# A change to a kernel

A Trainium2 kernel in raw Bass. Each change is traced through the code before it is run; then its result is given, and at the end why.

## The inputs

From the reference program:

~~~python
D_MODEL = 1024
BATCH = 1
SEQ = 256
DEPTH = 1
DEC_BATCH = 8
DEC_SEQ = 1
PAST_LEN = 1024
PAGE_SIZE = 128
SSM_EXPAND = 2
D_INNER = SSM_EXPAND * D_MODEL
SSM_HEAD_DIM = 64
SSM_HEADS = D_INNER // SSM_HEAD_DIM
SSM_GROUPS = 4
SSM_HEADS_PER_GROUP = SSM_HEADS // SSM_GROUPS
D_STATE = 128
CONV_WIDTH = 4
CONV_DIM = D_INNER + 2 * SSM_GROUPS * D_STATE
SSD_CHUNK = 128
ATTN_HEAD_DIM = 64
HEADS_PER_DIL_GROUP = 4
DIL_GROUPS = ((128, 1), (512, 4), (2048, 16))
N_ATTN_HEADS = HEADS_PER_DIL_GROUP * len(DIL_GROUPS)
ATTN_WIDTH = N_ATTN_HEADS * ATTN_HEAD_DIM
ATTN_OUT_WIDTH = HEADS_PER_DIL_GROUP * ATTN_HEAD_DIM
PROJ_SIZES = (D_INNER, CONV_DIM, SSM_HEADS, ATTN_WIDTH, ATTN_WIDTH, ATTN_WIDTH, D_MODEL, D_MODEL)
D_IN_PROJ = D_INNER + CONV_DIM + SSM_HEADS + 3 * ATTN_WIDTH + 2 * D_MODEL
N_EXPERTS = 32
TOP_K = 4
D_FF = D_MODEL
SWIGLU_LIMIT = 7.0
SWIGLU_ALPHA = 1.702
MOE_BLOCK = 128
ALPHA = (2.0 * DEPTH) ** 0.25
BETA = (8.0 * DEPTH) ** -0.25
~~~

The reference program's inputs, by name, type and shape:

~~~text
x_prompt: float32 [1, 256, 1024]
x_sample: float32 [8, 1, 1024]
state_ssm: float32 [1, 8, 32, 64, 128]
state_conv: float32 [1, 8, 3, 3072]
cache_kv_w128: float32 [1, 8, 128, 2, 4, 64]
cache_kv_w512: float32 [1, 8, 512, 2, 4, 64]
cache_kv_w2048: float32 [1, 8, 2048, 2, 4, 64]
w_in: float32 [1, 1024, 9504]
conv_w: float32 [1, 4, 3072]
conv_b: float32 [1, 3072]
dt_bias: float32 [1, 32]
a_log: float32 [1, 32]
d_skip: float32 [1, 32]
ssm_norm_g: float32 [1, 2048]
w_out_ssm: float32 [1, 2048, 1024]
w_out_attn: float32 [1, 256, 1024]
w_out: float32 [1, 1024, 1024]
ln1_g: float32 [1, 1024]
ln1_b: float32 [1, 1024]
w_router: float32 [1, 1024, 32]
b_router: float32 [1, 32]
w_gate_up: float32 [1, 32, 1024, 2048]
b_gate_up: float32 [1, 32, 2048]
w_down: float32 [1, 32, 1024, 1024]
b_down: float32 [1, 32, 1024]
ln2_g: float32 [1, 1024]
ln2_b: float32 [1, 1024]
~~~

## The kernel

This version passes the check below. Parts that the changes do not touch are left out, as marked.

~~~python
from contextlib import ExitStack
import numpy as np
import concourse.bass as bass
from concourse import mybir
F32 = mybir.dt.float32
F32R = mybir.dt.float32r
I32 = mybir.dt.int32
U32 = mybir.dt.uint32
ALU = mybir.AluOpType
ACT = mybir.ActivationFunctionType
X = mybir.AxisListType.X
P = 128
D = 1024
KT = D // P
TP, TS = 256, 8
T = TP + TS
INNER, HEADS, HP, NST, GROUPS = 2048, 32, 64, 128, 4
# ... lines 18 to 20 left out
ZT, XT, QT, GT = 16, 24, 18, 16
# ... lines 22 to 34 left out
NE, TOPK, FF = 32, 4, 1024
LIMIT, SW_ALPHA = 7.0, 1.702
BLK = 64
# ... lines 38 to 43 left out
N_SSM, N_ATT, N_OUT = 8, 1, 4
HSN = 2
GU_CH, DN_CH = 4, 2
SLOTS = 6
PAIR = GU_CH + DN_CH
NQ, QW = 4, 32
def bc(ap, shape):
    return ap.broadcast_to(shape)
def build(nc, x_prompt, x_sample, state_ssm, state_conv, cache_kv_w128, cache_kv_w512, cache_kv_w2048, w_in,
# ... lines 53 to 61 left out
    def S(name):
        if name not in sems:
            sems[name] = keep.enter_context(nc.semaphore(name))
        return sems[name]
# ... lines 66 to 68 left out
        def then(self, ins):
            self.n = self.n + 1
            ins.then_inc(self.sem, 1)
            self.eng.wait_ge(self.sem, self.n)
    with keep:
        def sb(stack, name, shape, dt=F32):
            return stack.enter_context(nc.sbuf_tensor(name, shape, dt))
        psum = keep.enter_context(nc.psum_tensor("psum", [P, 8, 512], F32))
        bank = [psum[:, i, :] for i in range(8)]
# ... lines 78 to 87 left out
        def stage(name):
            return S(next(s for s, names in STAGES.items() if name in names))
        def reached(name):
            s, names = next((s, names) for s, names in STAGES.items() if name in names)
            return S(s), names.index(name) + 1
        ident = sb(keep, "ident", [P, P])
        ones = sb(keep, "ones", [P, P])
        later = sb(keep, "later", [P, P])
        iota64 = sb(keep, "iota64", [P, BLK])
# ... lines 97 to 117 left out
        SM, XB = 0, 912
        QK = XB + XT * T
        ZA = QK + QT * T
        SA = ZA + ZT * T
# ... lines 122 to 132 left out
        qkv = place(QK, "qkv", [P, QT, T])
        zz = place(ZA, "zz", [P, ZT, T])
        gates = place(SA, "gates", [P, GT, T])
        xh = place(XX, "xh", [P, KT, T], F32R)
        xl = place(XX + KT * T, "xl", [P, KT, T], F32R)
        stsum = place(QK + 3936, "stsum", [P, XT, TS])
        stprod = place(QK + 4128, "stprod", [P, XT, TS, CW - 1])
        x_tok = place(ZA, "x_tok", [P, 3, D])
        wdt = place(QK + 1024, "wdt", [P, KT, HEADS])
        wdt_h = place(QK + 1280, "wdt_h", [P, KT, HEADS], F32R)
        wdt_l = place(QK + 1536, "wdt_l", [P, KT, HEADS], F32R)
        tail = place(QK, "tail", [11, XT, P])
        cs = place(QK + 12 * T, "cs", [P, XT, 32])
# ... lines 146 to 167 left out
        rstd = place(HA + 6208, "rstd", [P, GROUPS, T])
# ... lines 169 to 179 left out
        qk = place(QK, "qk", [P, 2, 3, 256])
        pj = place(QK + 1536, "pj", [P, TS, 3, QW])
        sown = place(QK + 2304, "sown", [P, 2, 256])
        own_head = place(QK + 2816, "own_head", [P, NQ])
        own_token = place(QK + 2824, "own_token", [P, NQ])
# ... lines 185 to 195 left out
        wmh = place(HA, "wmh", [P, 4, CH])
        wmx = place(XX, "wmx", [P, 2, CH])
        moe = ExitStack()
# ... lines 199 to 209 stand in the diff
        gate = sb(moe, "gate", [P, 3, TOPK])
        gsum = sb(moe, "gsum", [P, 3])
        pick = sb(moe, "pick", [P, 3, TOPK, NE])
        pick2 = sb(moe, "pick2", [P, 3, TOPK, NE])
        mask = sb(moe, "mask", [P, 3, NE])
        gm = sb(moe, "gm", [P, 3, NE])
        gmT = sb(moe, "gmT", [NE, T])
        strict = sb(moe, "strict", [P, P])
# ... lines 218 to 220 left out
        spare64 = sb(moe, "spare64", [P, NE])
        first64 = sb(moe, "first64", [P, NE])
        fold = sb(moe, "fold", [P, NE])
        lpart = sb(moe, "lpart", [P, T])
# ... lines 225 to 230 stand in the diff
        tab = sb(moe, "tab", [1, MAX_BLK + 5], I32)
        lnst = sb(moe, "lnst", [P, 3, 16])
        oneh = sb(moe, "oneh", [P, 3, BLK])
        ohg = sb(moe, "ohg", [P, 3, 2, BLK])
# ... lines 235 to 238 left out
        gsam = sb(moe, "gsam", [P, BLK])
# ... lines 240 to 245 left out
        ysamp = sb(moe, "ysamp", [TS, D])
        yjunk = sb(moe, "yjunk", [TS, D])
        sums = sb(moe, "sums", [TS, 8])
        x1T = [xres[:, t, 0:KT * r].rearrange("p (k i) -> p k i", k=KT) for t, r in ((0, P), (1, P), (2, TS))]
        part_cols = (slice(0, P), slice(P + TS, T), slice(P, P + TS))
# ... lines 251 to 282 left out
        def moe_slot(m):
            at = m % SLOTS
            two = (whm[:, 0:2, :], wmh[:, 0:2, :], wmh[:, 2:4, :], wmx[:, :, :], wnat[:, 0:2, :], wnat[:, 2:4, :])[at]
# ... lines 286 to 294 left out
        def _(sp):
# ... lines 296 to 363 left out
            def native(i):
                if i < RING:
                    sp.wait_ge(S("tile_done"), 2 * (N_PROJ - RING + i) + 2)
                else:
                    sp.wait_ge(S("native_used"), i - RING + 1)
                dst = wnat[:, native_slot(i), :]
                if i < N_SSM:
                    pair, half = divmod(i, 2)
# ... lines 372 to 409 left out
            for m in range(10):
                if m == 4:
# ... lines 412 to 414 left out
                    sp.wait_ge(S("native_used"), N_SSM + 1)
                elif m == 5:
                    sp.wait_ge(S("native_used"), N_SSM + 3)
# ... lines 418 to 421 left out
                elif m < 8:
# ... lines 423 to 451 left out
            for t in range(2):
                for half in range(2):
                    cols = slice(512 * half, 512 * half + 512)
                    sp.wait_ge(S("y_ready"), 2 * t + half + 1)
                    sp.dma_start(y_prompt[0, t * P:(t + 1) * P, cols], x1[:, t, cols]).then_inc(S("y_out"), 16)
            sp.wait_ge(S("y_out"), 64)
        @block.gpsimd
        def _(pool):
            own = Chain(pool, "pool_chain")
            g = nc.gpsimd
            g.memset(ones[:, :], 1.0).then_inc(stage("ones_ready"), 1)
            g.memset(step64[:, :], float(BLK)).then_inc(S("pool_z"), 1)
# ... lines 464 to 468 left out
            with nc.allow_non_contiguous_dma(reason="32 words"):
# ... lines 470 to 473 left out
            g.affine_select(out=later[:, :], in_=later[:, :], compare_op=ALU.is_ge, fill=0.0, base=0,
                            pattern=[[1, P]], channel_multiplier=-1).then_inc(S("consts_ready"), 1)
            g.iota(iota64[:, :], [[1, BLK]], base=1, channel_multiplier=0,
                   allow_small_or_imprecise_dtypes=True).then_inc(S("consts_ready"), 1)
            def c_tile(gi):
                pool.wait_ge(S("cexp_done"), gi + 1)
                ct = xbc[:, C0 + gi, P:2 * P].unsqueeze(1)
                g.tensor_tensor(ctile[:, :, :], ctile[:, :, :], bc(ct, [P, HPG, P]), ALU.mult).then_inc(
                    S("ctile_ready"), 1)
            for gi in range(GROUPS):
                c_tile(gi)
            for gi in range(GROUPS):
# ... lines 486 to 489 left out
            pool.wait_ge(S("yz_ready"), GROUPS + 1)
            for blk, base in enumerate((0, P, 0)):
                g.iota(reli[:, blk * P:(blk + 1) * P], [[-1, P]], base=base,
                       channel_multiplier=1).then_inc(S("rel_ready"), 1)
            pool.wait_ge(S("pssm_out"), 16 * GROUPS)
            g.iota(sback[:, :], [[-1, P]], base=P, channel_multiplier=0,
                   allow_small_or_imprecise_dtypes=True).then_inc(S("rel_ready"), 1)
# ... lines 497 to 502 stand in the diff
                    h = gi * HG + hg
                    g.tensor_scalar(pa[:, h, P:3 * P], pa[:, h, P:3 * P], ast[:, 7, 1, h:h + 1], None,
                                    ALU.mult).then_inc(S("pa_ready"), 1)
            for gi, (w, _) in enumerate(DIL):
                if w > TP:
                    dst = prompt_kv[gi][0, 0, 0:w - TP].rearrange("(p a) t h e -> p a (t h e)", p=P)
                    g.dma_start(dst, bc(zero[:, :].unsqueeze(1), [P, (w - TP) // P, 512])).then_inc(
                        S("zeros_out"), 16)
            pool.wait_ge(S("native_used"), N_SSM)
            g.memset(blkbase[:, :], 0.0).then_inc(S("pool_z"), 1)
            g.tensor_tensor(strict[:, :], later[:, :], ident[:, :], ALU.subtract).then_inc(S("ecol_ready"), 1)
            for dst, pattern, base in ((ecol[:, :], [[1, NE]], 0), (spare64[:, :], [[-BLK, NE]], BLK * (NE - 1)),
                                       (first64[:, :], [[BLK, NE]], 1),
                                       (limits[:, :, :].rearrange("p m e -> p (m e)"), [[BLK, TOPK], [0, NE]], BLK)):
                g.iota(dst, pattern, base=base, channel_multiplier=0,
                       allow_small_or_imprecise_dtypes=True).then_inc(S("ecol_ready"), 1)
            for n in range(MAX_OV):
                last = g.memset(ovc[0:1, n, :], float(n))
            last.then_inc(S("ecol_ready"), 1)
            g.iota(tabf[0:1, 0:MAX_BLK + 5], [[1, MAX_BLK + 5]], base=0, channel_multiplier=0,
                   allow_small_or_imprecise_dtypes=True).then_inc(S("ecol_ready"), 1)
# ... lines 524 to 526 left out
            def row_in_block(n, e):
                g.tensor_tensor(sl[:, :], slot[:, :, bass.ds(e, 1)].rearrange("p t e -> p (t e)"),
                                bc(blkbase[:, 0:1], [P, 3]), ALU.subtract).then_inc(S("sl_ready"), 1)
# ... lines 530 to 537 left out
            pool.wait_ge(*reached("slot_ready"))
# ... lines 539 to 544 left out
            with pool.Fori(1, nblk) as b:
# ... lines 546 to 550 left out
                pool.wait_ge(S("oneh_ready"), b + 1)
                row_in_block(b + 1, e2)
            rows_ = x1[0:TS, 2, :]
# ... lines 554 to 557 left out
            own.then(g.tensor_tensor(rows_, rows_, lnp[0:TS, 0, :], ALU.mult))
            g.tensor_tensor(rows_, rows_, lnp[0:TS, 1, :], ALU.add).then_inc(stage("ysamp_done"), 1)
# ... lines 560 to 562 left out
        def _(act):
# ... lines 564 to 601 left out
            def slot(m):
# ... lines 603 to 617 left out
                else:
                    a.activation(gates[:, m - G_AT, :], out, ACT.Sigmoid).then_inc(S("bank_free"), 1)
# ... lines 620 to 625 left out
            def tails_out(half):
                act.wait_ge(S("tail_psum"), 6 * half + 6)
# ... lines 628 to 635 left out
            for u in range(XT // 2):
                slot(2 * u)
                slot(2 * u + 1)
                if u == 0:
# ... lines 640 to 643 left out
                    a.activation(hcol[:, 2:3], hcol[:, 1:2], ACT.Exp).then_inc(S("dt_ln"), 1)
                if u == 1:
                    act.wait_ge(*reached("acum_ready"))
                    a.activation(dts[:, 4, 0:TP], dts[:, 4, 0:TP], ACT.Exp, scale=-1.0).then_inc(S("dt_exp"), 1)
                    a.activation(hcol[:, 4:5], acum[:, 1, P - 1:P], ACT.Exp).then_inc(S("dt_exp"), 1)
                    a.activation(dts[:, 7, 8:16], dts[:, 3, TP:T], ACT.Exp).then_inc(S("dt_exp"), 1)
# ... lines 650 to 671 left out
            def ssd_prepare(it):
# ... lines 673 to 679 left out
                if c == 1:
                    if gi:
                        act.wait_ge(S("ssd_y"), it - 1)
                    a.activation(ctile[:, :, :], lm, ACT.Exp).then_inc(S("cexp_done"), 1)
# ... lines 684 to 688 left out
                a.activation(lm, lm, ACT.Exp, scale=-1.0).then_inc(S("lexp_done"), 1)
# ... lines 690 to 719 left out
            act.wait_ge(S("ssd_y"), 2 * GROUPS)
            act.wait_ge(S("ssd_state"), 2 * GROUPS)
# ... lines 722 to 741 left out
            for gi in range(GROUPS):
                act.wait_ge(S("var_ready"), gi + 1)
                a.activation(rstd[:, gi, :], rstd[:, gi, :], ACT.Sqrt).then_inc(S("std_done"), 1)
            slot(68)
            slot(69)
            act.wait_ge(S("yz_ready"), GROUPS + 1)
# ... lines 748 to 751 left out
            slot(70)
            slot(71)
            act.wait_ge(*reached("qkvs_psum"))
            act.wait_ge(S("pssm_out"), 16 * GROUPS)
# ... lines 756 to 759 left out
            slot(72)
            slot(73)
# ... lines 762 to 781 left out
            for h in range(NH):
                act.wait_ge(S("amax_ready"), h + 1)
                a.activation(pa[:, h, 0:P], pa[:, h, 0:P], ACT.Exp, bias=ast[:, 1, 0, h:h + 1],
                             accum_out=ast[:, 2, 0, h:h + 1])
                a.activation(pa[:, h, P:3 * P], pa[:, h, P:3 * P], ACT.Exp, bias=ast[:, 1, 1, h:h + 1],
# ... lines 787 to 790 left out
            a.activation(ast[:, 5, :, :], ast[:, 5, :, :], ACT.Exp).then_inc(stage("aw_done"), 1)
# ... lines 792 to 810 left out
            a.activation(ss[:, :, :], ss[:, :, :], ACT.Exp).then_inc(stage("sexp_done"), 1)
# ... lines 812 to 814 left out
            a.activation(sst[:, 5, :], sst[:, 5, :], ACT.Exp).then_inc(stage("sw_done"), 1)
            act.wait_ge(*reached("pj_psum"))
            act.wait_ge(*reached("pj_clear"))
            for gi, (_, d) in enumerate(DIL):
# ... lines 819 to 821 left out
                             ACT.Copy).then_inc(S("pj_ready"), 1)
            act.wait_ge(S("oT_ready"), 3)
            act.wait_ge(S("kv_out"), 16 * 12)
            act.dma_start(xres[:, 0:2, :], x_prompt[0].rearrange("(t p) d -> p t d", p=P)).then_inc(S("xres_in"), 16)
# ... lines 826 to 833 stand in the diff
                act.wait_ge(S("var_ready"), GROUPS + nth + 1)
                a.activation(lnst[0:r, t, 14:15], lnst[0:r, t, 14:15], ACT.Sqrt).then_inc(S("std_done"), 1)
            deviation(2, 0)
            deviation(0, 1)
            act.wait_ge(S("x1T_psum"), 1)
            a.activation(x1T[2][:, :, :], bank[5][:, 0:KT * TS].rearrange("p (k i) -> p k i", k=KT), ACT.Copy).then_inc(
                S("x1T_ready"), 1)
            act.wait_ge(S("x1T_psum"), 2)
            a.activation(x1T[0][:, :, :], psum[:, 6:8, :].rearrange("p b (k i) -> p (b k) i", i=P), ACT.Copy).then_inc(
                S("x1T_ready"), 1)
            act.wait_ge(*reached("lpart0_psum"))
            a.activation(lpart[:, 0:P + TS], bank[4][:, 0:P + TS], ACT.Copy).then_inc(S("lpart_ready"), 1)
            deviation(1, 2)
            for half in range(2):
                act.wait_ge(S("x1T_psum"), 3 + half)
                a.activation(x1T[1][:, 4 * half:4 * half + 4, :], bank[half].rearrange("p (k i) -> p k i", i=P),
                             ACT.Copy).then_inc(S("x1T_ready"), 1)
            act.wait_ge(*reached("lpart1_psum"))
            a.activation(lpart[:, P + TS:T], bank[2][:, 0:P], ACT.Copy).then_inc(S("lpart_ready"), 1)
            act.dma_start(lnp[:, 0, :], ln2_g.broadcast_to([P, D])).then_inc(S("ln2_in"), 16)
            act.dma_start(lnp[:, 1, :], ln2_b.broadcast_to([P, D])).then_inc(S("ln2_in"), 16)
            act.wait_ge(*reached("gdiff_ready"))
            a.activation(gate[:, :, :], gate[:, :, :], ACT.Exp).then_inc(stage("gexp_done"), 1)
            act.wait_ge(*reached("gmT_psum"))
            a.activation(gmT[:, :], bank[3][0:NE, 0:T], ACT.Copy).then_inc(stage("gmT_ready"), 1)
            act.wait_ge(*reached("table_ready"))
            nblk = act.value_load(tab[0:1, MAX_BLK + 3:MAX_BLK + 4], min_val=NE, max_val=MAX_BLK)
            def sigmoid(b):
                act.wait_ge(S("gate_in"), b + 1)
# ... lines 863 to 867 left out
            def gate_rows(b):
                act.wait_ge(S("gt_done"), b + 1)
                a.activation(gtok[:, :], bank[2][:, 0:TP], ACT.Copy)
                a.activation(gsam[0:BLK, 0:TS], bank[2][0:BLK, TP:T], ACT.Copy)
                a.activation(gsam[BLK:P, QW:QW + TS], bank[2][BLK:P, TP:T], ACT.Copy).then_inc(S("gt_ready"), 1)
# ... lines 873 to 880 left out
            rows_, s = x1[0:TS, 2, :], sums
            a.activation(yjunk[:, :], rows_, ACT.Copy, scale=ALPHA).then_inc(S("ysamp_ready"), 1)
            act.wait_ge(S("sums_done"), 1)
            for half in range(2):
                a.activation(ysamp[:, 512 * half:512 * half + 512], bank[7][QW * half:QW * half + TS, :],
# ... lines 886 to 889 left out
            own.then(a.activation(s[:, 1:2], s[:, 0:1], ACT.Copy, scale=-1.0 / D))
            own.then(a.activation(yjunk[:, :], rows_, ACT.Square, bias=s[:, 1:2], accum_out=s[:, 3:4]))
            own.then(a.activation(s[:, 3:4], s[:, 3:4], ACT.Copy, scale=1.0 / D, bias=EPS))
# ... lines 893 to 901 left out
        def _(dve):
            v = nc.vector
            own = Chain(dve, "dve_chain")
            for k in range(KT):
                dve.wait_ge(S("xh_done"), k + 1)
                v.tensor_tensor(xl[:, k, :], bank[(k + 4) % 8][:, 0:T], xh[:, k, :].bitcast(F32), ALU.subtract).then_inc(
                    S("xl_done"), 1)
            def low(m):
# ... lines 910 to 912 left out
                v.tensor_tensor(half_of(wlow, m), half_of(wraw, m), high_of(m).bitcast(F32), ALU.subtract).then_inc(
# ... lines 914 to 917 left out
            v.tensor_tensor(wdt_l[:, :, :], wdt[:, :, :], wdt_h[:, :, :].bitcast(F32), ALU.subtract).then_inc(
# ... lines 919 to 930 left out
            own.then(v.tensor_tensor(stprod[:, :, :, :], cs[:, :, 5:29].rearrange("p f (b j) -> p f b j", j=CW - 1),
                                     bc(cs[:, :, 0:CW - 1].unsqueeze(2), [P, XT, TS, CW - 1]), ALU.mult))
# ... lines 933 to 947 left out
            v.tensor_copy(head4[:, :, :], bc(ident[0:HEADS, 0:HEADS].unsqueeze(2), [HEADS, HEADS, 4])).then_inc(
# ... lines 949 to 976 left out
            xs_ = xbc[:, X0:X0 + ZT, TP:T]
# ... lines 978 to 993 left out
            def ssd_scores(it):
# ... lines 995 to 997 left out
                v.tensor_tensor(lm, lm, bc(cbm[:, it % 2, :].unsqueeze(1), [P, HPG, P]), ALU.mult).then_inc(
                    S("scores_ready"), 1)
            def ssd_finish(it):
                gi, c = divmod(it, 2)
                cols = slice(c * P, (c + 1) * P)
# ... lines 1003 to 1059 left out
            dve.wait_ge(S("y_done"), 2 * GROUPS)
            dve.wait_ge(S("bank_free"), Q_AT)
            for i in range(ZT // 2):
                if i == 4:
                    dve.wait_ge(S("ysc_in"), 16)
                    v.tensor_tensor(xs_, ysf[:, :, :], xskip[:, :, :], ALU.add).then_inc(stage("ys_done"), 1)
                    dve.wait_ge(*reached("ys_done"))
                    v.tensor_tensor(zz[:, :, TP:T], zz[:, :, TP:T], xs_, ALU.mult).then_inc(S("yz_ready"), 1)
# ... lines 1068 to 1079 left out
            for gi in range(GROUPS):
                dve.wait_ge(S("std_done"), gi + 1)
# ... lines 1082 to 1135 left out
            def gated_a(pair):
                dve.wait_ge(S("native_used"), 2 * pair + 2)
# ... lines 1138 to 1145 left out
            def query_times_keys(b):
# ... lines 1147 to 1149 left out
                at = 2 * (b % 2)
# ... lines 1151 to 1153 left out
                v.tensor_tensor(pr[:, 0:2, :], keys01[:, :, b, :], bank[at].rearrange("p (g c) -> p g c", g=2), ALU.mult)
                v.tensor_tensor(pr[0:keys[2], 2, :], keys2[0:keys[2], b, :], bank[at + 1][0:keys[2], 0:256],
# ... lines 1156 to 1170 left out
            for gi, (w, d) in enumerate(DIL):
# ... lines 1172 to 1183 left out
            for gi in range(3):
                n = keys[gi]
                part = ss[:, gi * HG:(gi + 1) * HG, 0:n]
                at = bank[4][QW:QW + TS, 0:256] if gi == 2 else bank[4 + gi][0:TS, :]
                last = v.scalar_tensor_tensor(out=part, in0=at.rearrange("b (h j) -> b h j", j=n), scalar=SCALE, in1=part,
# ... lines 1189 to 1191 left out
            v.tensor_tensor(ss[:, :, :], ss[:, :, :], bc(sst[:, 0, :].unsqueeze(2), [TS, NH, P + 1]),
                            ALU.subtract).then_inc(stage("sarg_ready"), 1)
# ... lines 1194 to 1200 left out
            own.then(v.tensor_tensor(ss[:, :, :], ss[:, :, :], bc(sst[:, 7, :].unsqueeze(2), [TS, NH, P + 1]), ALU.mult))
            v.tensor_copy(sst[:, 1, :], sst[:, 7, :]).then_inc(stage("sp_ready"), 1)
            own.then(v.tensor_tensor(selfo[:, :].rearrange("b (h e) -> b h e", e=DH),
                                     vs.rearrange("b (h e) -> b h e", e=DH),
                                     bc(ss[:, :, P:P + 1], [TS, NH, DH]), ALU.mult))
# ... lines 1206 to 1212 left out
            v.tensor_tensor(sown[:, :, :].rearrange("p r (h e) -> p r h e", e=DH),
                            bank[5].rearrange("p (r h e) -> p r h e", r=2, e=DH),
                            bc(own_head[:, :].unsqueeze(1).unsqueeze(3), [P, 2, HG, DH]), ALU.mult).then_inc(
                S("sown_ready"), 1)
            dve.wait_ge(*reached("so_psum"))
            v.tensor_copy(oT[:, :, TP:T], bank[4][:, 0:2 * TS].rearrange("p (f b) -> p f b", b=TS)).then_inc(
                S("oT_ready"), 1)
# ... lines 1220 to 1225 stand in the diff
                ga = gates[:, 2 * pair:2 * pair + 2, :]
                v.tensor_tensor(ga, ga, gb, ALU.add).then_inc(S("merge_done"), 1)
            def statistics(t, nth):
                r = P if t < 2 else TS
                st = lnst[0:r, t, :]
                own.then(v.bn_aggr(st[:, 12:14], st[:, 0:12]))
                v.tensor_scalar(st[:, 14:15], st[:, 13:14], EPS, None, ALU.add).then_inc(S("var_ready"), 1)
            def scaled_rows(t, nth, done):
                r = P if t < 2 else TS
                st = lnst[0:r, t, :]
                for half in range(2):
                    cols = slice(512 * half, 512 * half + 512)
                    xs_ = x1[0:r, t, cols]
                    v.scalar_tensor_tensor(out=xs_, in0=xs_, scalar=st[:, 12:13], in1=lnp[0:r, 0, cols],
                                           op0=ALU.subtract, op1=ALU.mult)
                dve.wait_ge(S("std_done"), GROUPS + nth + 1)
                own.then(v.reciprocal(st[:, 14:15], st[:, 14:15]))
                for half in range(2):
                    cols = slice(512 * half, 512 * half + 512)
                    xs_ = x1[0:r, t, cols]
                    v.scalar_tensor_tensor(out=xs_, in0=xs_, scalar=st[:, 14:15], in1=lnp[0:r, 1, cols],
                                           op0=ALU.mult, op1=ALU.add).then_inc(S(done), 1)
            for z in (x1[:, 2, :], lg[:], ixf[:], gate[:], pick[:], mask[:]):
                last = v.memset(z, 0.0)
            own.then(last)
            v.memset(mx[:], 0.0)
            v.memset(cnt[:, 3, :], 1.0)
# ... lines 1253 to 1260 stand in the diff
                        cols = slice(256 * q, 256 * q + 256)
                        last = v.scalar_tensor_tensor(out=x1[0:r, t, cols], in0=xres[0:r, t, cols], scalar=ALPHA,
                                                      in1=bank[4][QW * q:QW * q + TS, 0:256], op0=ALU.mult, op1=ALU.add)
                    own.then(last)
                for half in range(2):
                    cols = slice(512 * half, 512 * half + 512)
# ... lines 1267 to 1282 stand in the diff
                own.then(v.tensor_tensor(pick[0:r, t, :, :], bc(ecol[0:r, :].unsqueeze(1), [r, TOPK, NE]),
                                         bc(ixf[0:r, t, 0:TOPK].unsqueeze(2), [r, TOPK, NE]), ALU.is_equal))
# ... lines 1285 to 1301 stand in the diff
            own.then(v.tensor_tensor(delta, incl, over_, ALU.subtract))
            own.then(v.scalar_tensor_tensor(out=delta, in0=delta, scalar=float(BLK), in1=spare64[:, :], op0=ALU.mult,
                                            op1=ALU.add))
            own.then(v.scalar_tensor_tensor(out=slot[:, :, :], in0=rank, scalar=float(BLK), in1=each_tile(delta),
                                            op0=ALU.is_ge, op1=ALU.mult))
# ... lines 1307 to 1316 stand in the diff
            own.then(v.tensor_tensor(gate[:, :, :], gate[:, :, :], bc(gsum[:, :].unsqueeze(2), [P, 3, TOPK]), ALU.mult))
            own.then(v.tensor_tensor(pick2[:, :, :, :].rearrange("p t j e -> p (t j) e"),
                                     pick[:, :, :, :].rearrange("p t j e -> p (t j) e"),
                                     bc(gate[:, :, :].rearrange("p t j -> p (t j)").unsqueeze(2), [P, 3 * TOPK, NE]),
# ... lines 1321 to 1326 left out
            own.then(v.tensor_tensor(ovc[:, :, :], ovc[:, :, :], bc(incl[0:1, :].unsqueeze(1), [1, MAX_OV, NE]),
# ... lines 1328 to 1337 left out
            def one_hot(n):
                dve.wait_ge(S("sl_ready"), n + 1)
                dve.wait_ge(S("ohg_ready"), n)
                v.tensor_tensor(oneh[:, :, :], bc(iota64[:, :].unsqueeze(1), [P, 3, BLK]),
                                bc(sl[:, :].unsqueeze(2), [P, 3, BLK]), ALU.is_equal).then_inc(S("oneh_ready"), 1)
            def gated(b):
                dve.wait_ge(S("oneh_ready"), b + 1)
                dve.wait_ge(S("gcol_ready"), b + 1)
                v.tensor_tensor(ohg[:, :, :, :], bc(oneh[:, :, :].unsqueeze(2), [P, 3, 2, BLK]),
                                bc(gcol[:, :].unsqueeze(2).unsqueeze(3), [P, 3, 2, BLK]), ALU.mult).then_inc(
                    S("ohg_ready"), 1)
            def hidden(b):
# ... lines 1350 to 1354 left out
                v.tensor_tensor(hb[:, :].rearrange("p (h f r) -> p h f r", h=2, r=QW),
                                hturn[:, :].rearrange("p (h f r) -> p h f r", h=2, r=QW),
                                bc(bcur[:, :].unsqueeze(1).unsqueeze(3), [P, 2, 2 * KT, QW]), ALU.add).then_inc(
# ... lines 1358 to 1386 left out
            for t in range(2):
                dve.wait_ge(S("sums_done"), 2 + t)
                for half in range(2):
                    cols = slice(512 * half, 512 * half + 512)
                    own.then(v.scalar_tensor_tensor(out=x1[:, t, cols], in0=x1[:, t, cols], scalar=ALPHA,
                                                    in1=bank[3 + 2 * t + half], op0=ALU.mult, op1=ALU.add))
                    last = v.bn_stats(lnst[:, t, 6 * half:6 * half + 6], x1[:, t, cols])
                own.then(last)
                if t == 1:
                    dve.wait_ge(*reached("ystd_ready"))
                    v.reciprocal(sums[:, 5:6], sums[:, 4:5]).then_inc(stage("yrstd_ready"), 1)
# ... lines 1398 to 1400 left out
        def _(pe):
# ... lines 1402 to 1443 left out
            def conv_tails(u):
# ... lines 1445 to 1449 left out
                for f in (2 * u, 2 * u + 1):
                    at = bank[3 + f // 4] if f < 12 else bank[f // 4 - 3]
# ... lines 1452 to 1477 left out
            mm(bank[2][:, 0:HEADS], ones[0:HEADS, :], dts[:, 6, 0:HEADS], start=True, stop=True).then_inc(stage("dt_psum"), 1)
# ... lines 1479 to 1482 left out
            def ssd_prepare(it):
                gi, c = divmod(it, 2)
                cols = slice(c * P, (c + 1) * P)
# ... lines 1486 to 1488 left out
                else:
                    pe.wait_ge(S("consts_ready"), 2)
# ... lines 1491 to 1495 left out
                mm(bank[1][:, P:2 * P], xbc[:, B0 + gi, cols], xbc[:, C0 + gi, cols], start=True, stop=True).then_inc(
# ... lines 1497 to 1527 left out
            def bc_spread(b):
# ... lines 1529 to 1532 left out
                for gi in range(GROUPS):
                    rows_ = slice(QW * gi, QW * gi + QW)
                    one = QW * gi + QW - TS + b
# ... lines 1536 to 1556 left out
            def square_sums(gi):
                pe.wait_ge(S("ysq_sum"), gi + 1)
                mm(bank[gi][:, 0:T], ones[:, :], ysq[:, gi % 2, 0, :], start=True, stop=True).then_inc(S("ss_psum"), 1)
# ... lines 1560 to 1567 left out
            pe.wait_ge(S("var_ready"), GROUPS)
            pe.wait_ge(S("hout_ready"), GROUPS)
# ... lines 1570 to 1589 left out
            def from_ssm(n):
                pair, r = divmod(n, 4)
# ... lines 1592 to 1595 left out
                if r == 0 and pair:
                    pe.wait_ge(S("a_read"), pair)
# ... lines 1598 to 1604 left out
                if r % 2:
                    last.then_inc(S("native_used"), 1)
# ... lines 1607 to 1618 left out
            def weights_times_v(m):
                hg, gi = divmod(m, 3)
                pe.wait_ge(S("pT_ready"), m + 1)
                rows_ = slice(DH * (hg % 2), DH * (hg % 2) + DH)
                cols = slice((hg // 2) * P, (hg // 2) * P + P)
                vcol = slice((hg % 2) * DH, (hg % 2) * DH + DH)
                vt = kvtok[:, :, 6 + 2 * gi + hg // 2, vcol]
                mm(bank[2][rows_, cols], vt[:, 0, :], pT[:, m % 2, 0:P], start=(gi == 0), stop=(gi == 2))
                mm(bank[3][rows_, cols], vt[:, 0, :], pT[:, m % 2, P:2 * P], start=(gi == 0), stop=False)
                mm(bank[3][rows_, cols], vt[:, 1, :], pT[:, m % 2, 2 * P:3 * P], start=False,
                   stop=(gi == 2)).then_inc(S("pv_done"), 1)
            def query_spread(b):
                if b >= 2:
                    pe.wait_ge(S("qk_made"), b - 1)
                one = bc(ident[0:TS, b:b + 1], [TS, P])
                q = qkvs[:, 0:6, :].rearrange("b f c -> b (f c)")
                at = 2 * (b % 2)
                mm(bank[at], one, q[:, 0:512], start=True, stop=True)
                mm(bank[at + 1][:, 0:256], one, q[:, 512:768], start=True, stop=True).then_inc(S("q_psum"), 1)
# ... lines 1638 to 1652 left out
            for n in range(NH + 1):
                if n == 4:
                    pe.wait_ge(S("qk_done"), TS)
                    pe.wait_ge(S("score_read"), NH)
                    for h in range(NH):
                        gi, hg = divmod(h, HG)
                        k = keys[gi]
                        at = bank[4][QW:QW + TS, hg * k:hg * k + k] if gi == 2 else bank[4 + gi][0:TS, hg * k:hg * k + k]
                        last = (mm if gi == 2 else tr)(at, stok[0:k, h, :], ident[0:k, 0:k])
# ... lines 1662 to 1691 left out
                    last = mm(bank[4][:, TS * f + NQ * r:TS * f + NQ * r + NQ], sown[:, r, f * P:(f + 1) * P],
                              own_token[:, :], start=False, stop=(r == 1))
            last.then_inc(stage("so_psum"), 1)
            def native_rows(i):
# ... lines 1696 to 1701 stand in the diff
                if m == 6:
                    pe.wait_ge(S("a_read"), 4)
                for a_ in range(2):
                    last = mm(bank[m][:, 0:T], w[:, a_, m * P:(m + 1) * P], oT[:, a_, :], start=(a_ == 0),
                              stop=(a_ == 1))
# ... lines 1707 to 1709 left out
            w = [native_rows(N_SSM + N_ATT + j) for j in range(N_OUT)]
            for k in range(KT):
                for q in range(NQ):
                    last = mm(bank[4][QW * q:QW * q + TS, 0:256], gates[:, k, TP:T], w[k // 2][:, k % 2, 256 * q:256 * q + 256],
                              start=(k == 0), stop=(k == KT - 1))
            last.then_inc(S("mix_psum"), 1)
            def turn_rows(t, ks):
                r = P if t < 2 else TS
                for k in ks:
                    at = (bank[6 + k // 4][:, (k % 4) * P:(k % 4 + 1) * P], bank[k // 4][:, (k % 4) * P:(k % 4 + 1) * P],
# ... lines 1720 to 1740 stand in the diff
                for q in range(NQ):
                    last = mm(at[QW * q:QW * q + QW, cols], wr[:, 4 * i + q, :], x1T[t][:, 4 * i + q, :], start=(i == 0),
                              stop=(i == 1))
                return last
            def logits_sum(t):
                at = (bank[5][:, P:P + NE], bank[3][:, 0:NE], bank[5][0:TS, P + NE:P + 2 * NE])[t]
# ... lines 1747 to 1761 stand in the diff
            for i in range(2):
                pe.wait_ge(S("x1T_ready"), 3 + i)
                last = logits_part(1, i)
# ... lines 1765 to 1784 stand in the diff
                        mm(bank[3 + 2 * t + half], gmT[:, t * P:(t + 1) * P], bdn[:, 512 * half:512 * half + 512],
                           start=True, stop=False)
                mm(bank[7][0:BLK, :], zero[:, 0:BLK], zero[:, :], start=True, stop=False)
                for half in range(2):
                    mm(bank[7][QW * half:QW * half + TS, :], gmT[:, TP:T], bdn[:, 512 * half:512 * half + 512],
                       start=False, stop=False)
            def gather(n):
                pe.wait_ge(S("oneh_ready"), n + 1)
                for h in range(2):
                    for t in range(3):
                        for q in range(NQ):
                            src = x1[:, t, :].rearrange("p (j q i a) -> p q j a i", q=NQ, i=QW, a=2)[:, q, :, :, :]
                            last = mm(bank[0][q * QW:(q + 1) * QW, 256 * h:256 * h + 256], oneh[:, t, h * QW:(h + 1) * QW],
                                      src, start=(t == 0), stop=(t == 2))
                last.then_inc(S("gath_done"), 1)
            def gate_up(b, m0, rep):
                pe.wait_ge(S("xst_ready"), b + 1)
                for j in range(GU_CH):
                    moe_landed(pe, m0 + j, rep)
                    w = moe_slot(m0 + j).rearrange("p (a u j q c) -> p a q u j c", a=2, u=2, j=2, q=NQ)
                    for a_ in range(2):
                        k = 2 * j + a_
                        for h in range(2):
                            for q in range(NQ):
                                last = mm(bank[h][q * QW:(q + 1) * QW, :], xst[:, h, k, :], w[:, a_, q, :, :, :],
                                          start=(k == 0), stop=(k == KT - 1))
                    last.then_inc(S("chunk_used"), 1)
            def down(b, m0, rep, final=False):
                pe.wait_ge(S("hst_ready"), b + 1)
                pe.wait_ge(S("gt_ready"), b + 1)
                for j in range(DN_CH):
# ... lines 1816 to 1819 left out
                    for c in range(4):
# ... lines 1821 to 1823 left out
                        for half in range(2):
                            col = c * D + 512 * half
                            last = mm(bank[2][BLK * half:BLK * half + BLK, :], hst[:, k, :, :].rearrange("p h r -> p (h r)"),
# ... lines 1827 to 1833 left out
            def combine(b, final):
                pe.wait_ge(S("orow_ready"), b + 1)
                if final:
                    mm(bank[7][0:BLK, :], gsam[:, :], orow[:, :], start=False, stop=True).then_inc(S("sums_done"), 1)
                for t in range(2):
                    for half in range(2):
                        rows_ = slice(BLK * half, BLK * half + BLK)
                        last = mm(bank[3 + 2 * t + half], gtok[rows_, t * P:(t + 1) * P], orow[rows_, :], start=False,
                                  stop=final)
                    if final:
# ... lines 1844 to 1849 stand in the diff
                r = P if t < 2 else TS
                last = tr(bank[3][0:NE, t * P:t * P + r], gm[0:r, t, :], ident[0:r, 0:r])
            last.then_inc(stage("gmT_psum"), 1)
            gate_up(0, 0, 0)
# ... lines 1854 to 1868 left out
_INS = ["x_prompt", "x_sample", "state_ssm", "state_conv", "cache_kv_w128", "cache_kv_w512", "cache_kv_w2048", "w_in",
        "conv_w", "conv_b", "dt_bias", "a_log", "d_skip", "ssm_norm_g", "w_out_ssm", "w_out_attn", "w_out", "ln1_g",
        "ln1_b", "w_router", "b_router", "w_gate_up", "b_gate_up", "w_down", "b_down", "ln2_g", "ln2_b"]
_KV = [w for w, _ in DIL]
_OUTS = ([(1, TP, D), (TS, 1, D), (1, 1, HEADS, HP, NST), (1, 1, CW - 1, CONV_DIM)]
# ... lines 1874 to 1876 left out
def kernel(**inputs):
# ... lines 1878 to 1885 left out
    for i, shape in enumerate(_OUTS):
# ... lines 1887 to 1890 left out
~~~

## The check

Each version is built for the chip and then run in the instruction-level simulator with its race detector on. The run must end, and the outputs must be finite and agree with the reference within bounds. A version can fail by a data race, a semaphore race, a deadlock, NaN or inf, wrong values, a read of memory that it has not written, or a refusal by the build. The simulator fills memory that was never written with NaN and refuses most reads of bytes that still belong to an earlier tile. The race detector takes semaphore waits and drains, with what follows from them, as order. Queue order serves between TensorE's matmuls and transposes, except in the row-tile case below; on another engine it does not order a compute instruction's write after an earlier compute instruction's read, whatever the distance. It also counts as data races, when nothing orders them, two engines on one PSUM bank and 32-partition quadrant, reads included; two matmuls from different row tiles of one tiling mode into one bank and quadrant; and two Pool instructions in which different Q7 cores both read or both write the same 16 partitions, the cores being counted from each operand's start partition. A wait on an engine's compute instruction covers its earlier compute instructions. Most reads of SBUF or PSUM bytes last written under another tensor's name are refused, padding included.

## Change 1, to the kernel above

~~~diff
--- before.py
+++ after.py
@@ -199,11 +199,13 @@
         xres = sb(moe, "xres", [P, 3, D])
         lnp = sb(moe, "lnp", [P, 2, D])
         bdn = sb(moe, "bdn", [NE, D])
+        sb(moe, "moe_gap", [P, QK - 6144])
+        x1 = sb(moe, "x1", [P, 3, D])
+        lg = sb(moe, "lg", [P, 3, NE])
         wr = sb(moe, "wr", [P, KT, NE])
         br = sb(moe, "br", [P, NE])
-        sb(moe, "moe_gap", [P, QK - 6432])
-        x1 = sb(moe, "x1", [P, 3, D])
-        lg = sb(moe, "lg", [P, 3, NE])
+        lncol = sb(moe, "lncol", [P, KT])
+        bw = sb(moe, "bw", [P, NE])
         mx = sb(moe, "mx", [P, 3, 8])
         ix = sb(moe, "ix", [P, 3, 8], U32)
         ixf = sb(moe, "ixf", [P, 3, 8])
@@ -225,6 +227,7 @@
         cnt = sb(moe, "cnt", [P, 4, NE])
         slot = sb(moe, "slot", [P, 3, NE])
         sl = sb(moe, "sl", [P, 3])
+        sl0 = sb(moe, "sl0", [P, 3])
         blkbase = sb(moe, "blkbase", [P, 1])
         ovc = sb(moe, "ovc", [1, MAX_OV, NE])
         tabf = sb(moe, "tabf", [1, MAX_BLK + 5])
@@ -497,6 +500,10 @@
             pool.wait_ge(S("scores_psum"), NH)
             pool.wait_ge(S("qkvs_ready"), 2)
             g.memset(pj[:, :, :, :], 0.0).then_inc(stage("pj_clear"), 1)
+            with nc.allow_non_contiguous_dma(reason="one column per partition"):
+                g.dma_start(wr[:, :, :], w_router[0].rearrange("(k p) e -> p k e", p=P)).then_inc(S("router_w"), 16)
+                g.dma_start(br[:, :], b_router.broadcast_to([P, NE])).then_inc(S("router_w"), 16)
+                g.dma_start(lncol[:, :], ln1_b[0].rearrange("(k p) -> p k", p=P)).then_inc(S("router_w"), 16)
             pool.wait_ge(*reached("coef_ready"))
             for hg in range(HG):
                 for gi in range(3):
@@ -826,8 +833,6 @@
             act.dma_start(xres[0:TS, 2, :], x_sample.rearrange("b s d -> (b s) d")).then_inc(S("xres_in"), 16)
             act.dma_start(lnp[:, 0, :], ln1_g.broadcast_to([P, D])).then_inc(S("xres_in"), 16)
             act.dma_start(lnp[:, 1, :], ln1_b.broadcast_to([P, D])).then_inc(S("xres_in"), 16)
-            act.dma_start(wr[:, :, :], w_router[0].rearrange("(k p) e -> p k e", p=P)).then_inc(S("router_in"), 16)
-            act.dma_start(br[:, :], b_router.broadcast_to([P, NE])).then_inc(S("router_in"), 16)
             act.dma_start(bdn[:, :], b_down[0]).then_inc(S("router_in"), 16)
             def deviation(t, nth):
                 r = P if t < 2 else TS
@@ -1220,6 +1225,9 @@
             gated_a(3)
             for pair in range(KT // 2):
                 dve.wait_ge(S("branch_b"), pair + 1)
+                if pair == 2:
+                    dve.wait_ge(S("router_w"), 48)
+                    v.tensor_tensor(bw[:, :], bank[4][:, 288:288 + NE], br[:, :], ALU.add).then_inc(S("bw_ready"), 1)
                 gb = gates[:, KT + 2 * pair:KT + 2 * pair + 2, :]
                 own.then(v.tensor_tensor(gb, psum[:, 2 * pair:2 * pair + 2, 0:T], gb, ALU.mult))
                 dve.wait_ge(S("a_read"), pair + 1)
@@ -1253,8 +1261,11 @@
             own.then(v.memset(gsum[:], 1.0))
             own.then(v.tensor_reduce(fold[:, :], ident[:, :].rearrange("p (q e) -> p e q", e=NE), X, ALU.add))
             dve.wait_ge(S("xres_in"), 64)
-            for nth, t in enumerate((2, 0, 1)):
+            dve.wait_ge(S("ecol_ready"), 7)
+            dve.wait_ge(S("bw_ready"), 1)
+            def centred(nth, t):
                 r = P if t < 2 else TS
+                st = lnst[0:r, t, :]
                 dve.wait_ge(S("mix_psum"), nth + 1)
                 if t == 2:
                     for q in range(NQ):
@@ -1267,16 +1278,32 @@
                     if t < 2:
                         own.then(v.scalar_tensor_tensor(out=x1[0:r, t, cols], in0=xres[0:r, t, cols], scalar=ALPHA,
                                                         in1=bank[2 * t + half], op0=ALU.mult, op1=ALU.add))
-                    last = v.bn_stats(lnst[0:r, t, 6 * half:6 * half + 6], x1[0:r, t, cols])
+                    last = v.bn_stats(st[:, 6 * half:6 * half + 6], x1[0:r, t, cols])
                 own.then(last)
                 statistics(t, nth)
-                scaled_rows(t, nth, "x1_rows")
-            dve.wait_ge(S("router_in"), 48)
-            dve.wait_ge(S("ecol_ready"), 7)
+                for half in range(2):
+                    cols = slice(512 * half, 512 * half + 512)
+                    xs_ = x1[0:r, t, cols]
+                    v.scalar_tensor_tensor(out=xs_, in0=xs_, scalar=st[:, 12:13], in1=lnp[0:r, 0, cols],
+                                           op0=ALU.subtract, op1=ALU.mult).then_inc(S("x1_rows"), 1)
+            def one_over(nth, t):
+                r = P if t < 2 else TS
+                st = lnst[0:r, t, :]
+                dve.wait_ge(S("std_done"), GROUPS + nth + 1)
+                own.then(v.reciprocal(st[:, 14:15], st[:, 14:15]))
+            def normed(t, turned):
+                r = P if t < 2 else TS
+                dve.wait_ge(S("x1T_psum"), turned)
+                for half in range(2):
+                    cols = slice(512 * half, 512 * half + 512)
+                    xs_ = x1[0:r, t, cols]
+                    v.scalar_tensor_tensor(out=xs_, in0=xs_, scalar=lnst[0:r, t, 14:15], in1=lnp[0:r, 1, cols],
+                                           op0=ALU.mult, op1=ALU.add).then_inc(S("x1_done"), 1)
             logits = (bank[5][:, P:P + NE], bank[3][:, 0:NE], bank[5][0:TS, P + NE:P + 2 * NE])
             def choose(t):
                 r = P if t < 2 else TS
-                own.then(v.tensor_tensor(lg[0:r, t, :], logits[t], br[0:r, :], ALU.add))
+                own.then(v.scalar_tensor_tensor(out=lg[0:r, t, :], in0=logits[t], scalar=lnst[0:r, t, 14:15],
+                                                in1=bw[0:r, :], op0=ALU.mult, op1=ALU.add))
                 own.then(v.max(mx[0:r, t, :], lg[0:r, t, :]))
                 own.then(v.max_index(ix[0:r, t, :], mx[0:r, t, :], lg[0:r, t, :]))
                 own.then(v.tensor_copy(ixf[0:r, t, :], ix[0:r, t, :]))
@@ -1285,17 +1312,32 @@
                 v.tensor_reduce(mask[0:r, t, :], pick[0:r, t, :, :].rearrange("p j e -> p e j"), X,
                                 ALU.add).then_inc(S("mask_made"), 1)
                 v.tensor_scalar(gate[0:r, t, :], mx[0:r, t, 0:TOPK], mx[0:r, t, 0:1], None, ALU.subtract)
+            centred(0, 2)
+            centred(1, 0)
+            one_over(0, 2)
+            one_over(1, 0)
+            normed(2, 1)
+            normed(0, 2)
             dve.wait_ge(*reached("logits0_psum"))
             choose(0)
             choose(2)
+            centred(2, 1)
+            one_over(2, 1)
             dve.wait_ge(*reached("logits1_psum"))
             choose(1)
             v.tensor_copy(gsum[:, 0:1], gsum[:, 0:1]).then_inc(stage("gdiff_ready"), 1)
+            normed(1, 4)
             dve.wait_ge(*reached("rank_psum"))
-            rank, total = bank[6][:, 0:3 * NE].rearrange("p (t e) -> p t e", e=NE), bank[6][:, 3 * NE:4 * NE]
+            rank, total = bank[6][:, 0:3 * NE].rearrange("p (t e) -> p t e", e=NE), bank[7][:, 0:NE]
             over_, incl, delta, ones_ = cnt[:, 0, :], cnt[:, 1, :], cnt[:, 2, :], cnt[:, 3, :]
             def each_tile(ap):
                 return bc(ap.unsqueeze(1), [P, 3, NE])
+            dve.wait_ge(S("consts_ready"), 2)
+            dve.wait_ge(S("mask_made"), 3)
+            own.then(v.scalar_tensor_tensor(out=sl0[:, :].unsqueeze(2), in0=rank[:, :, 0:1], scalar=1.0,
+                                            in1=mask[:, :, 0:1], op0=ALU.add, op1=ALU.mult))
+            v.tensor_tensor(oneh[:, :, :], bc(iota64[:, :].unsqueeze(1), [P, 3, BLK]), bc(sl0[:, :].unsqueeze(2), [P, 3, BLK]),
+                            ALU.is_equal).then_inc(S("oneh_ready"), 1)
             own.then(v.tensor_tensor(above[:, :, :], bc(total.unsqueeze(1), [P, TOPK, NE]), limits[:, :, :], ALU.is_gt))
             own.then(v.tensor_reduce(over_, above[:, :, :].rearrange("p m e -> p e m"), X, ALU.add))
             own.then(v.tensor_tensor_scan(incl, ones_, over_, 0.0, ALU.mult, ALU.add))
@@ -1307,10 +1349,6 @@
             own.then(v.tensor_tensor(slot[:, :, :], slot[:, :, :], rank, ALU.add))
             own.then(v.tensor_tensor(slot[:, :, :], slot[:, :, :], each_tile(first64[:, :]), ALU.add))
             v.tensor_tensor(slot[:, :, :], slot[:, :, :], mask[:, :, :], ALU.mult).then_inc(stage("slot_ready"), 1)
-            dve.wait_ge(*reached("slot_ready"))
-            dve.wait_ge(S("consts_ready"), 2)
-            v.tensor_tensor(oneh[:, :, :], bc(iota64[:, :].unsqueeze(1), [P, 3, BLK]), bc(slot[:, :, 0:1], [P, 3, BLK]),
-                            ALU.is_equal).then_inc(S("oneh_ready"), 1)
             dve.wait_ge(*reached("gexp_done"))
             own.then(v.tensor_reduce(gsum[:, :], gate[:, :, :], X, ALU.add))
             own.then(v.reciprocal(gsum[:, :], gsum[:, :]))
@@ -1696,6 +1734,9 @@
                 native_ready(pe, i)
                 return wnat[:, native_slot(i), :].rearrange("p (a n) -> p a n", a=2)
             from_ssm(15)
+            pe.wait_ge(S("router_w"), 48)
+            for k in range(KT):
+                mm(bank[4][:, 288:288 + NE], bc(lncol[:, k:k + 1], [P, P]), wr[:, k, :], start=(k == 0), stop=(k == KT - 1))
             pe.wait_ge(S("oT_ready"), 3)
             w = native_rows(N_SSM)
             for m in range(KT):
@@ -1720,21 +1761,6 @@
                           bank[5][:, TS * k:TS * k + TS])[t]
                     last = tr(at, x1[0:r, t, k * P:(k + 1) * P], ident[0:r, 0:r])
                 last.then_inc(S("x1T_psum"), 1)
-            for t in range(2):
-                for j in range(N_OUT):
-                    for a_ in range(2):
-                        for half in range(2):
-                            last = mm(bank[2 * t + half], gates[:, 2 * j + a_, t * P:t * P + P],
-                                      w[j][:, a_, 512 * half:512 * half + 512], start=(j == 0 and a_ == 0),
-                                      stop=(j == N_OUT - 1 and a_ == 1))
-                    if j == N_OUT - 1:
-                        last.then_inc(S("mix_psum"), 1)
-                    elif t == 1:
-                        last.then_inc(S("native_used"), 1)
-                    if t == 1 and j == 2:
-                        pe.wait_ge(S("x1_rows"), 4)
-                        turn_rows(2, range(KT))
-                        turn_rows(0, range(KT))
             def logits_part(t, i):
                 at = bank[2] if t == 1 else bank[4]
                 cols = slice(0, P) if t == 1 else part_cols[t]
@@ -1747,15 +1773,40 @@
                 return mm(at, lpart[:, part_cols[t]], fold[:, :], start=True, stop=True)
             def rank_of(at, m, s, first, final):
                 return mm(bank[6][:, at * NE:(at + 1) * NE], m[:, :], mask[:, s, :], start=first, stop=final)
-            pe.wait_ge(S("router_in"), 48)
-            pe.wait_ge(S("x1T_ready"), 2)
-            for t in (0, 2):
-                logits_part(t, 0)
-                last = logits_part(t, 1)
-            last.then_inc(stage("lpart0_psum"), 1)
-            pe.wait_ge(S("lpart_ready"), 1)
-            logits_sum(0)
-            logits_sum(2).then_inc(stage("logits0_psum"), 1)
+            for t in range(2):
+                for j in range(N_OUT):
+                    for a_ in range(2):
+                        if t == 1 and j == 3 and a_ == 1:
+                            pe.wait_ge(S("lpart_ready"), 1)
+                            logits_sum(0)
+                            logits_sum(2).then_inc(stage("logits0_psum"), 1)
+                        for half in range(2):
+                            last = mm(bank[2 * t + half], gates[:, 2 * j + a_, t * P:t * P + P],
+                                      w[j][:, a_, 512 * half:512 * half + 512], start=(j == 0 and a_ == 0),
+                                      stop=(j == N_OUT - 1 and a_ == 1))
+                    if j == N_OUT - 1:
+                        last.then_inc(S("mix_psum"), 1)
+                    elif t == 1:
+                        last.then_inc(S("native_used"), 1)
+                    if t == 1 and j == 1:
+                        pe.wait_ge(S("x1_rows"), 4)
+                        turn_rows(2, range(KT))
+                        turn_rows(0, range(KT))
+                    if t == 1 and j == 2:
+                        pe.wait_ge(S("x1T_ready"), 2)
+                        for at in (0, 2):
+                            logits_part(at, 0)
+                            last = logits_part(at, 1)
+                        last.then_inc(stage("lpart0_psum"), 1)
+            pe.wait_ge(S("ecol_ready"), 7)
+            pe.wait_ge(S("mask_made"), 2)
+            rank_of(0, strict, 0, True, True)
+            rank_of(2, ones, 0, True, False)
+            rank_of(2, strict, 2, False, True)
+            for s in (0, 2):
+                rank_of(1, ones, s, s == 0, False)
+            for s in (0, 2):
+                mm(bank[7][:, 0:NE], ones[:, :], mask[:, s, :], start=(s == 0), stop=False)
             for i in range(2):
                 pe.wait_ge(S("x1_rows"), 5 + i)
                 turn_rows(1, range(4 * i, 4 * i + 4))
@@ -1765,20 +1816,12 @@
             last.then_inc(stage("lpart1_psum"), 1)
             pe.wait_ge(S("lpart_ready"), 2)
             logits_sum(1).then_inc(stage("logits1_psum"), 1)
-            pe.wait_ge(S("ecol_ready"), 7)
-            pe.wait_ge(S("mask_made"), 2)
-            rank_of(0, strict, 0, True, True)
-            rank_of(2, ones, 0, True, False)
-            rank_of(2, strict, 2, False, True)
-            for s in (0, 2):
-                rank_of(1, ones, s, s == 0, False)
             pe.wait_ge(S("mask_made"), 3)
             rank_of(1, strict, 1, False, True)
-            for s in range(3):
-                last = rank_of(3, ones, s, s == 0, s == 2)
-            last.then_inc(stage("rank_psum"), 1)
+            mm(bank[7][:, 0:NE], ones[:, :], mask[:, 1, :], start=False, stop=True).then_inc(stage("rank_psum"), 1)
             def experts_bias():
                 pe.wait_ge(*reached("gmT_ready"))
+                pe.wait_ge(S("router_in"), 16)
                 pe.wait_ge(*reached("zero_ready"))
                 for t in range(2):
                     for half in range(2):
@@ -1844,6 +1887,7 @@
                         last.then_inc(S("sums_done"), 1)
                 if not final:
                     mm(bank[7][0:BLK, :], gsam[:, :], orow[:, :], start=False, stop=False)
+            pe.wait_ge(S("x1_done"), 6)
             gather(0)
             pe.wait_ge(*reached("gm_ready"))
             for t in range(3):
~~~

### Trace

1. The diff, in order.
 a. SBUF: `moe_gap` shrinks by nothing but its formula, `wr` and `br` move behind `lg`; `lncol`, `bw`, `sl0` are new.
 b. Pool: three DMAs (`wr`, `br`, `lncol`) after the `pj` memset, semaphore `router_w` to 48.
 c. ACT: the `wr` and `br` DMAs go; `router_in` is left with `bdn` only.
 d. DVE merge loop: at pair 2 reads `bank[4][:, 288:320]` and writes `bw`, `bw_ready`.
 e. DVE layer norm: `centred`, `one_over`, `normed`; `choose` folds in 1/std and `bw`; `x1_done`.
 f. DVE: `sl0`, the first `oneh` earlier, `total` moves to bank 7.
 g. PE: eight matmuls into `bank[4][:, 288:320]` after `from_ssm(15)`.
 h. PE: turns and logits interleaved with the t = 1 mix, ranks after it; totals in bank 7; waits `router_in` 16 and `x1_done` 6.

2. SBUF layout. `xres` 3072 + `lnp` 2048 + `bdn` 1024 = 6144 words, and QK = 912 + 24·264 = 7248. The old gap began at 6144 + 288 = 6432, the new one at 6144; both put `x1` at word 7248, so it stays on QK. `lg` ends at 10416; `wr` takes 10416 to 10672, `br` to 10704, `lncol` to 10712, `bw` to 10744. Everything from `mx` moves up 328 words. Does `wr` fall on live data? It is QK+3168 to QK+3424, past `pj` (ends QK+2304), `sown` (QK+2816) and `own_token` (QK+2828), but inside old `qkv` tiles 12 and 13. The Pool has waited for `scores_psum` NH and `qkvs_ready` 2. Whether the copies of V and any name in lines 185 to 195 are finished with is in omitted lines; left open without a finding.

3. Shifted tensors written early by the Pool: `mx` 10744, then `mask` ends 11704, `gm` 11800, `gmT` 12064, `strict` 12064 to 12192, which is now in the `zz` area (ZA = 12000). `strict` is written after `native_used` ≥ 8. `from_ssm(n)` increments at odd r, so the eighth increment is n = 15, the last reader of the gated rows there. That write is ordered.

4. `router_w`. Three DMAs add 16 each; both consumers wait for 48, the full total, so no partial count is used. `lncol` is [128, 8] fed as `bc(lncol[:, k:k+1], [P, P])`, the stationary form already used with `ident`. Matmul k gives in every output partition the sum over p of b[128k+p]·`wr`[p,k,e], so the eight sum to ln1_b times the router. All operands are SBUF, the output is PSUM, 32 columns. Legal.

5. Where do the eight matmuls stand against earlier users of bank 4? The PE order is
 `last.then_inc(stage("so_psum"), 1)`, the definition of `native_rows`, `from_ssm(15)`, `pe.wait_ge(S("router_w"), 48)`, the matmuls into `bank[4][:, 288:320]`, and only then `pe.wait_ge(S("oT_ready"), 3)`.
 The DVE side: `dve.wait_ge(*reached("so_psum"))`, then `v.tensor_copy(oT[:, :, TP:T], bank[4][:, 0:2 * TS]...)`, which increments `oT_ready`. So the DVE reads bank 4, columns 0 to 15, all four quadrants, starting at `so_psum`, while the PE after `so_psum` is free to write the same bank at columns 288 to 319.

6. Does something close that? `router_w` comes from Pool DMAs whose issue depends on `qkvs_ready` and `scores_psum`, both earlier than the copy, so it says nothing of it. `from_ssm(15)` has pair 3, r 3: the printed `a_read` wait applies only at r = 0. Even `a_read` 3 would come from `gated_a(2)`, while the copy stands just before `gated_a(3)`. `gated_a(3)` itself waits for `native_used` 8, the increment of `from_ssm(15)`, so it cannot be what the PE waited for. Lines 1592 to 1595 and 1598 to 1604 are not printed, but they belong to all sixteen calls. Before the change the first bank 4 write after `so_psum` was m = 4 of the attention loop, behind `oT_ready` 3. The new matmuls jump ahead of that wait. The column ranges are disjoint, but the Trainium skill's PSUM page says that two engines on one bank and 32-partition quadrant collide whatever the address, and that the chip does not arbitrate. The finding: TensorE write against VectorE read on bank 4, unordered.

7. The later life of bank 4. At m = 4 the branch matmul starts on columns 0 to 263; `start` clears bits for the bank, not data, so columns 288 to 319 survive. The DVE reads `bw` after `branch_b` 3, i.e. banks 4 and 5 are done, and the PE goes on to banks 6 and 7. The next bank 4 write, the sample mix, needs `gates` merged through all pairs; the guard is presumably in lines 1707 to 1709, and merges 2 and 3 follow `bw` on the DVE. That part is sound on the printed lines.

8. Layer norm trips. `centred(0, 2)` and `centred(1, 0)` give `x1_rows` 2 and 4; PE t = 1, j = 1 waits for 4, turning tiles 2 and 0. `normed(2, 1)` and `normed(0, 2)` wait `x1T_psum` 1 and 2 before overwriting `x1`. `centred(2, 1)` gives 5 and 6, the turn of tile 1 raises `x1T_psum` to 3 and 4, and `normed(1, 4)` waits 4. `x1_done` reaches 6 and `gather(0)` waits for 6. Values: (c·rstd)·W + b·W + br, which is the old logit.

9. Progress. PE at j = 2 waits `x1T_ready` 2, fed by ACT after `deviation(0, 1)`, whose `var_ready` the two `centred` calls supplied. At j = 3 it waits `lpart_ready` 1, fed by `lpart0_psum`. `mask_made` 2 comes from `choose(0)` and `choose(2)`, which need only `logits0_psum`. `centred(2, 1)` needs `mix_psum` 3, already issued before that wait. No cycle.

10. Ranks. Banks 6 and 7 were last read by the ACT copy behind `x1T_ready` 2. Totals in bank 7 open with s = 0 and close with tile 1 at `rank_psum`. `sl0` is (rank + 1)·mask for expert 0, whose first block has base 0; this is the old slot while the rank is below 64, and a larger rank matches no `iota64` value. `bdn` is covered by `router_in` 16.

11. Weighing. The layout, the algebra and the new PE order hold on printed lines. Step 6 is a pair that no semaphore orders, on every schedule, and the detector counts a bank and quadrant shared by two engines. The forecast is a data race on PSUM bank 4 between the `lncol` matmuls and the DVE copy into `oT`.

Verdict before the run: it fails with a data race (chance of passing: 10 in 100).

### Result

The version failed with a data race.

~~~text
PsumBankConflict: PSUM bank conflict (core 0): DVE READ(psum) and the earlier PE WRITE(psum) both use PSUM bank 4, partitions 0-31, and nothing orders them: the earlier instruction is PE instruction #2192 and engine DVE is only synchronized with PE instructions through #2183.
Prior Instruction I-5261 :  PE Matmult wait:S[router_w]>=48 out=[dt.float32@psum_set+2336:[[4096, 128], [1, 32]]] in=[dt.float32@wr_set:[[256, 128], [1, 32]], dt.float32@lncol_set:[[8, 128], [0, 128]]] start_tensor_calc=True stop_tensor_calc=False tile_size=(128, 128) tile_position=(0, 0) 
Current Instruction I-2434 : DVE TensorCopy wait:S[pe_stage]>=8 out=[dt.float32@oT_set+256:[[528, 128], [264, 2], [1, 8]]] in=[dt.float32@psum_set+2048:[[4096, 128], [1, 16]]]  update:S[oT_ready]++1
~~~

## Trying a fix

Step 6 found this: I-5261, PE #2192, writes bank 4 behind `router_w` only; I-2434, the `oT` copy, knows PE through #2183. `oT_ready` 3 must come first. Step 8 missed `ln2_b` landing in `lnp[:, 1, :]` before `normed(1, 4)`; `x1_done` 6 must precede it.

~~~diff
--- before.py
+++ after.py
@@ -857,7 +857,8 @@
             a.activation(lpart[:, P + TS:T], bank[2][:, 0:P], ACT.Copy).then_inc(S("lpart_ready"), 1)
             act.dma_start(lnp[:, 0, :], ln2_g.broadcast_to([P, D])).then_inc(S("ln2_in"), 16)
-            act.dma_start(lnp[:, 1, :], ln2_b.broadcast_to([P, D])).then_inc(S("ln2_in"), 16)
             act.wait_ge(*reached("gdiff_ready"))
             a.activation(gate[:, :, :], gate[:, :, :], ACT.Exp).then_inc(stage("gexp_done"), 1)
+            act.wait_ge(S("x1_done"), 6)
+            act.dma_start(lnp[:, 1, :], ln2_b.broadcast_to([P, D])).then_inc(S("ln2_in"), 16)
             act.wait_ge(*reached("gmT_psum"))
             a.activation(gmT[:, :], bank[3][0:NE, 0:T], ACT.Copy).then_inc(stage("gmT_ready"), 1)
@@ -1735,8 +1736,8 @@
                 return wnat[:, native_slot(i), :].rearrange("p (a n) -> p a n", a=2)
             from_ssm(15)
+            pe.wait_ge(S("oT_ready"), 3)
             pe.wait_ge(S("router_w"), 48)
             for k in range(KT):
                 mm(bank[4][:, 288:288 + NE], bc(lncol[:, k:k + 1], [P, P]), wr[:, k, :], start=(k == 0), stop=(k == KT - 1))
-            pe.wait_ge(S("oT_ready"), 3)
             w = native_rows(N_SSM)
             for m in range(KT):
~~~

The copy that raises `oT_ready` needs only `so_psum`, so the earlier wait closes the bank 4 pair without a cycle. On ACT, `x1_done` 6 follows `normed(1, 4)`, which needs `logits1_psum` and so `lpart_ready` 2, already given; `ln2_in` still totals 32. What remains is `wr` and its neighbours on old `qkv` bytes, whose last readers stand likely in left-out lines, and left-out waits on shared counts. A pass is likelier than not. Chance of passing: 77 in 100.

The patched version passed the check.

The pass confirms the earlier `oT_ready` wait for bank 4, though the patched version was not run on a chip. The patch cures the fault and gives up that the `lncol` matmuls could start before `oT_ready` 3; its other hunk also issues the `ln2_b` DMA later. The `ln2_b` hunk mends a pair that the printed lines leave unordered, but no run tested it alone. "needs only `so_psum`" holds for the copy's own wait; the DVE queue also puts earlier work before it. The remark on `wr` guessed at left-out lines.

## Why change 1 failed

The check's stated rule decides: two engines on one PSUM bank and 32-partition quadrant race unless something orders them, reads included, even in disjoint columns. Before the change, the next printed bank 4 matmul after `so_psum` stood behind `oT_ready` 3.

On a chip the results would suffer if the two overlapped: the PSUM page of the Trainium skill measures `PSUM_COLLISION` and wrong read data for such a pair, disjoint columns included (not run here).

The trace in hindsight. The forecast was right. Steps 5 and 6 decided it.

Step 1: "`moe_gap` shrinks by nothing but its formula" is false: it grows from 7248 − 6432 = 816 to 7248 − 6144 = 1104 words. Step 2 places `wr` "inside old `qkv` tiles 12 and 13"; QK+3168 to QK+3424 lies in tile 12 alone, which ends at 13·264 = 3432. Step 2 also moves everything from `mx` up by 328 words; what stands behind the new `sl0` moves further. Step 3 heads its list "written early by the Pool", but the printed lines show that only for `strict`; `mx` and `mask` are written by the DVE and `gmT` by ACT. Step 7 has the DVE read `bw` after `branch_b` 3; there it reads bank 4 and writes `bw`.

Step 8 checks `normed(1, 4)` against `x1T_psum` but not its read of `lnp[:, 1, :]`, which the ACT DMA of `ln2_b`, placed behind `lpart1_psum`, may overwrite; no run reports it, and the patched version puts that DMA behind `x1_done` 6.

The result settles step 6's unseen lines of `from_ssm`: they gave no order. Steps 2, 3 and 7 also rested on left-out lines.

To carry over. When matmuls are inserted ahead of an existing wait, check for each PSUM bank and 32-partition quadrant they write which other engine's reads or writes that wait covered; disjoint columns of one bank and quadrant do not separate two engines.
